# A change to a kernel

A Trainium2 kernel in Tile. Each change is traced through the code before it is run; then its result is given, and at the end why.

## The reference

~~~python
import jax, jax.numpy as jnp
from jax import lax
import numpy as np
D_MODEL = 2048
BATCH = 1
SEQ = 128
DEPTH = 1
DEC_BATCH = 1
DEC_SEQ = 512
PAST_LEN = 128
GRID_W = 64
N_HEADS = 8
QK_NOPE_DIM = 128
ROPE_DIM = 64
V_DIM = 128
KV_RANK = 256
ATTN_W = N_HEADS * V_DIM
CONV_W = D_MODEL - ATTN_W
CONV_K = 3
Q_COLS = N_HEADS * (QK_NOPE_DIM + ROPE_DIM)
IN_COLS = Q_COLS + KV_RANK + ROPE_DIM + 3 * CONV_W
D_FF = -(-8 * D_MODEL // (3 * 256)) * 256
Q_BLOCK = 128
ROPE_THETA = 10000.0
EPS = 1e-6
kernel_name = "hybrid_mla_shortconv_diffusion_step"
def _rms_norm(x, g):
    xf = x.astype(jnp.float32)
    y = xf * lax.rsqrt(jnp.mean(xf * xf, axis=-1, keepdims=True) + EPS)
    return (y * g.astype(jnp.float32)).astype(x.dtype)
def _axial_rope(length):
    rows = length // GRID_W
    row = jnp.repeat(jnp.arange(rows, dtype=jnp.float32), GRID_W)
    col = jnp.tile(jnp.arange(GRID_W, dtype=jnp.float32), rows)
    n_freq = ROPE_DIM // 4
    inv = ROPE_THETA ** (-jnp.arange(n_freq, dtype=jnp.float32) / n_freq)
    ang = jnp.concatenate([row[:, None] * inv, col[:, None] * inv], axis=-1)
    return jnp.cos(ang), jnp.sin(ang)
def _apply_rope(x, cos, sin):
    xf = x.astype(jnp.float32)
    x1, x2 = xf[..., :ROPE_DIM // 2], xf[..., ROPE_DIM // 2:]
    return jnp.concatenate([x1 * cos - x2 * sin, x2 * cos + x1 * sin], axis=-1).astype(x.dtype)
def _decompress(ckv, w_uk, w_uv):
    return (jnp.einsum('blr,rhd->blhd', ckv, w_uk),
            jnp.einsum('blr,rhd->blhd', ckv, w_uv))
def _attention(q_nope, q_rope, k_nope, k_rope, v):
    b, lq, h, _ = q_nope.shape
    nb = lq // Q_BLOCK
    scale = (QK_NOPE_DIM + ROPE_DIM) ** -0.5
    qn = q_nope.reshape(b, nb, Q_BLOCK, h, QK_NOPE_DIM).transpose(1, 0, 2, 3, 4)
    qr = q_rope.reshape(b, nb, Q_BLOCK, h, ROPE_DIM).transpose(1, 0, 2, 3, 4)
    def block(args):
        qn_b, qr_b = args
        s = (jnp.einsum('bqhd,bkhd->bhqk', qn_b, k_nope)
             + jnp.einsum('bqhr,bkr->bhqk', qr_b, k_rope))
        p = jax.nn.softmax(s.astype(jnp.float32) * scale, axis=-1).astype(v.dtype)
        return jnp.einsum('bhqk,bkhd->bqhd', p, v)
    o = lax.map(block, (qn, qr))
    return o.transpose(1, 0, 2, 3, 4).reshape(b, lq, h * V_DIM)
def _short_conv(bg, cg, u, w):
    z = cg * u
    zp = jnp.pad(z, ((0, 0), (1, 1), (0, 0)))
    y = zp[:, :-2] * w[0] + zp[:, 1:-1] * w[1] + zp[:, 2:] * w[2]
    return bg * y
def _layer(x, mod, rope, ctx_ckv, ctx_kr, w_in, g_kv, w_uk, w_uv, w_conv,
           g_attn_out, g_conv_out, w_out, g_norm1, g_norm2, w_gate_up, w_down):
    b, l, _ = x.shape
    shift1, scale1, gate1, shift2, scale2, gate2 = jnp.split(mod, 6, axis=-1)
    h = _rms_norm(x, g_norm1) * (1 + scale1) + shift1
    proj = h @ w_in
    o1 = Q_COLS
    o2 = o1 + KV_RANK
    o3 = o2 + ROPE_DIM
    q, ckv, kr, bg, cg, u = jnp.split(proj, [o1, o2, o3, o3 + CONV_W, o3 + 2 * CONV_W], axis=-1)
    ckv = _rms_norm(ckv, g_kv)
    q = q.reshape(b, l, N_HEADS, QK_NOPE_DIM + ROPE_DIM)
    q_nope, q_rope = q[..., :QK_NOPE_DIM], q[..., QK_NOPE_DIM:]
    k_nope, v = _decompress(ckv, w_uk, w_uv)
    if rope is None:
        k_rope = kr
    else:
        cos, sin = rope
        q_rope = _apply_rope(q_rope, cos[None, :, None, :], sin[None, :, None, :])
        kr_lat = _apply_rope(kr, cos[None], sin[None])
        ck_nope, cv = _decompress(ctx_ckv, w_uk, w_uv)
        k_nope = jnp.concatenate([ck_nope, k_nope], axis=1)
        v = jnp.concatenate([cv, v], axis=1)
        k_rope = jnp.concatenate([ctx_kr, kr_lat], axis=1)
    attn = _attention(q_nope, q_rope, k_nope, k_rope, v)
    conv = _short_conv(bg, cg, u, w_conv)
    mixed = jnp.concatenate([_rms_norm(attn, g_attn_out), _rms_norm(conv, g_conv_out)], axis=-1) @ w_out
    x = x + gate1 * mixed
    h2 = _rms_norm(x, g_norm2) * (1 + scale2) + shift2
    gte, up = jnp.split(h2 @ w_gate_up, 2, axis=-1)
    x = x + gate2 * ((jax.nn.silu(gte) * up) @ w_down)
    return x, ckv, kr
def setup_inputs(seed: int = 0) -> dict:
    key = jax.random.key(seed)
    ks = jax.random.split(key, 24)
    f32 = jnp.float32
    def nrm(k, shape, s=1.0):
        return jax.random.normal(k, shape, f32) * s
    def gain(k, shape):
        return 1.0 + 0.05 * jax.random.normal(k, shape, f32)
    return {
        'x_prompt': nrm(ks[0], (BATCH, SEQ, D_MODEL)),
        'x_sample': nrm(ks[1], (DEC_BATCH, DEC_SEQ, D_MODEL)),
        'cache_ckv': nrm(ks[2], (DEC_BATCH, DEPTH, PAST_LEN, KV_RANK)),
        'cache_krope': nrm(ks[3], (DEC_BATCH, DEPTH, PAST_LEN, ROPE_DIM)),
        'c': nrm(ks[4], (DEC_BATCH, D_MODEL)),
        'c_ctx': nrm(ks[5], (D_MODEL,)),
        'w_ada': nrm(ks[6], (DEPTH, D_MODEL, 6 * D_MODEL), 0.5 * D_MODEL ** -0.5),
        'b_ada': nrm(ks[7], (DEPTH, 6 * D_MODEL), 0.02),
        'g_norm1': gain(ks[8], (DEPTH, D_MODEL)),
        'w_in': nrm(ks[9], (DEPTH, D_MODEL, IN_COLS), D_MODEL ** -0.5),
        'g_kv': gain(ks[10], (DEPTH, KV_RANK)),
        'w_uk': nrm(ks[11], (DEPTH, KV_RANK, N_HEADS, QK_NOPE_DIM), KV_RANK ** -0.5),
        'w_uv': nrm(ks[12], (DEPTH, KV_RANK, N_HEADS, V_DIM), KV_RANK ** -0.5),
        'w_conv': nrm(ks[13], (DEPTH, CONV_K, CONV_W), CONV_K ** -0.5),
        'g_attn_out': gain(ks[14], (DEPTH, ATTN_W)),
        'g_conv_out': gain(ks[15], (DEPTH, CONV_W)),
        'w_out': nrm(ks[16], (DEPTH, D_MODEL, D_MODEL), D_MODEL ** -0.5),
        'g_norm2': gain(ks[17], (DEPTH, D_MODEL)),
        'w_gate_up': nrm(ks[18], (DEPTH, D_MODEL, 2 * D_FF), D_MODEL ** -0.5),
        'w_down': nrm(ks[19], (DEPTH, D_FF, D_MODEL), D_FF ** -0.5),
        'g_final': gain(ks[20], (D_MODEL,)),
    }
def reference(x_prompt, x_sample, cache_ckv, cache_krope, c, c_ctx, w_ada, b_ada, g_norm1,
              w_in, g_kv, w_uk, w_uv, w_conv, g_attn_out, g_conv_out, w_out, g_norm2,
              w_gate_up, w_down, g_final):
    rope = _axial_rope(x_sample.shape[1])
    xp, xs = x_prompt, x_sample
    new_ckv, new_kr = [], []
    for l in range(DEPTH):
        mod_ctx = (jax.nn.silu(c_ctx) @ w_ada[l] + b_ada[l])[None, None, :]
        mod_lat = (jax.nn.silu(c) @ w_ada[l] + b_ada[l])[:, None, :]
        ws = (w_in[l], g_kv[l], w_uk[l], w_uv[l], w_conv[l], g_attn_out[l], g_conv_out[l],
              w_out[l], g_norm1[l], g_norm2[l], w_gate_up[l], w_down[l])
        xp, ckv_l, kr_l = _layer(xp, mod_ctx, None, None, None, *ws)
        new_ckv.append(ckv_l)
        new_kr.append(kr_l)
        xs, _, _ = _layer(xs, mod_lat, rope, cache_ckv[:, l], cache_krope[:, l], *ws)
    y_prompt = _rms_norm(xp, g_final)
    y_sample = _rms_norm(xs, g_final)
    new_ckv_arr = jnp.stack(new_ckv, axis=1)
    new_kr_arr = jnp.stack(new_kr, axis=1)
    return (y_prompt, y_sample, new_ckv_arr, new_kr_arr)
_drawn_inputs = setup_inputs
def setup_inputs(seed=0):
    import zlib
    import numpy as np
    out = dict(_drawn_inputs(seed))
    spreads = {}
    factors = {'cache_krope': 3.351, 'g_attn_out': 5.654, 'g_conv_out': 5.62, 'g_norm2': 4.099}
    for name, (base, spread) in spreads.items():
        noise = np.random.default_rng([zlib.crc32(name.encode()), seed]).standard_normal(out[name].shape)
        drawn = base * np.exp(spread * noise) if base else spread * noise
        out[name] = __import__('jax').numpy.asarray(drawn.astype(out[name].dtype))
    for name, factor in factors.items():
        out[name] = (out[name] * factor).astype(out[name].dtype)
    return out
~~~

## The kernel

This version passes the check below.

~~~python
from contextlib import ExitStack
import numpy as np
import concourse.bacc as bacc
import concourse.bass as bass
import concourse.tile as tile
from concourse import mybir
from concourse.bass_utils import run_bass_kernel_spmd
F32 = mybir.dt.float32
F32R = mybir.dt.float32r
AF = mybir.ActivationFunctionType
ALU = mybir.AluOpType
AX = mybir.AxisListType
P = 128
D = 2048
KT = D // P
NH = 8
NOPE = 128
ROPE = 64
KVR = 256
CW = 1024
DFF = 5632
NMID = DFF // P
CHUNK = 4
NCH = NMID // CHUNK
S = 512
C = 128
QK = NOPE + ROPE
SCALE = QK ** -0.5
EPS = 1e-6
GRID_W = 64
NR, NT = 54, 6
NEARLY = 8
GROUPS = [[0]] + [[k, k + 1] for k in range(1, 15, 2)] + [[15]]
RATES = (1.25, 0.0, 1.0, 1.0, 1.6)
LAG = 1
_OFF = {}
_n = 0
for _name, _w in (("bada", 2 * 96), ("g1", 2 * KT), ("g2", 2 * KT), ("gkv", 2),
                  ("gattn", 8), ("gconv", 8), ("gfin", KT), ("wconv", 24), ("ident", P),
                  ("ctx", 2 * P), ("ctxkr", P), ("sel", 4)):
    _OFF[_name] = (_n, _n + _w)
    _n += _w
NCONST = _n
def build(nc, a):
    with tile.TileContext(nc) as tc, ExitStack() as es:
        pool = es.enter_context(tc.tile_pool(name="sb", bufs=1))
        psum = es.enter_context(tc.tile_pool(name="ps", bufs=1, space=bass.MemoryType.PSUM))
        _emit(nc, tc, pool, psum, a)
class _Halves:
    def __init__(self, t0, t1):
        self.t = (t0, t1)
    def __getitem__(self, key):
        return self.t[key[1]][key[0], key[2]]
def _emit(nc, tc, pool, psum, a):
    V, A, T, G = nc.vector, nc.scalar, nc.tensor, nc.gpsimd
    def R(dtype=F32, shape=(P, 2, 320), name="r"):
        return pool.tile(list(shape), dtype, name=name, tag="R", bufs=NR)
    def T1(dtype=F32, shape=(P, 2, 320), name="t1"):
        return pool.tile(list(shape), dtype, name=name, tag="T1", bufs=NT)
    def T2(dtype=F32, shape=(P, 2, 320), name="t2"):
        return pool.tile(list(shape), dtype, name=name, tag="T2", bufs=NT)
    def tagged(tag, shape, bufs, dtype=F32):
        return pool.tile(list(shape), dtype, name=tag, tag=tag, bufs=bufs)
    def small(shape, name, bufs=2):
        return tagged(name, shape, bufs)
    def psA():
        return psum.tile([P, 2, 512], F32, name="psA", tag="psA", bufs=2)
    def psB():
        return psum.tile([P, 512], F32, name="psB", tag="psB", bufs=4)
    def sam(t):
        return t[:, :, 0:256]
    def pro(t):
        return t[:, :, 256:320]
    def row(t):
        return t[:, :, 0:320]
    def two(ap, n):
        return ap.rearrange("p (j n) -> p j n", j=2)
    PARTS = ((0, sam), (1, pro))
    def last_of(engine):
        return next(i for i in reversed(nc.cur_bb.bb.instructions) if i.engine == engine.engine)
    class after:
        def __init__(self, *ins):
            self.c = [tc.issue_after(i) for i in ins]
        def __enter__(self):
            for c in self.c:
                c.__enter__()
        def __exit__(self, *e):
            for c in self.c:
                c.__exit__(*e)
    def split(hi, lo, src):
        A.copy(hi, src)
        return V.tensor_tensor(lo, src, hi.bitcast(F32), op=ALU.subtract)
    def split_mul(hi, lo, src, s):
        A.mul(hi, src, s)
        V.scalar_tensor_tensor(lo, src, s, hi.bitcast(F32), op0=ALU.mult, op1=ALU.subtract)
    def load(src, shape):
        raw = tagged("wr", shape, 3)
        nc.sync.dma_start(raw, src)
        return raw
    def wsplit(raw):
        hi, lo = tagged("wh", raw.shape, 4, F32R), tagged("wl", raw.shape, 4, F32R)
        newest[V] = split(hi, lo, raw).ins
        background()
        return hi, lo
    def mm3(out, w, x, first, last, n=320, halves=(0, 1)):
        for i, (p, q) in enumerate(((0, 0), (0, 1), (1, 0))):
            for j in halves:
                newest[T] = T.matmul(out[:, j, 0:n], w[p], x[q][:, j, 0:n], start=first and i == 0, stop=last and i == 2).ins
    cc = pool.tile([P, KT, 2], F32, name="cc")
    nc.sync.dma_start(cc, a["cc"])
    const = pool.tile([P, NCONST], F32, name="const")
    def cst(name, *dims):
        lo, hi = _OFF[name]
        ap = const[:, lo:hi]
        if len(dims) == 2:
            ap = ap.rearrange("p (a b) -> p a b", a=dims[0])
        return ap
    ident = cst("ident")
    bada = cst("bada", 96, 2)
    ones = pool.tile([P, P], F32, name="ones")
    G.memset(ones, 1.0)
    eps = pool.tile([P, 1], F32, name="eps")
    G.memset(eps, EPS)
    sc = pool.tile([P, KT, 2], F32, name="sc")
    scp = R(F32, (P, KT, 32))
    G.memset(scp, 0.0)
    A.activation(sc, cc, AF.Silu)
    A.copy(scp[:, :, 0:2], sc)
    mod1 = pool.tile([P, KT, 2, 2], F32, name="mod1")
    mod2 = pool.tile([P, 64, 2], F32, name="mod2")
    def rstd(ssq, width, halves=(0, 1), out=None, wide=False):
        out = out or R()
        v, t = T2(), T1()
        pa = psA() if wide else None
        ps = {j: pa[:, j, 0:320] if wide else psB()[:, 0:320] for j in halves}
        for j in halves:
            T.matmul(ps[j], ones, ssq[:, j, :], start=True, stop=True)
        for j in halves:
            A.activation(t[:, j, :], ps[j], AF.Ln, bias=eps, scale=1.0 / width)
            V.tensor_scalar(v[:, j, :], ps[j], 1.0 / width, EPS, op0=ALU.mult, op1=ALU.add)
        hs = slice(halves[0], halves[-1] + 1)
        vv, tt, oo = v[:, hs, :], t[:, hs, :], out[:, hs, :]
        A.activation(oo, tt, AF.Exp, scale=-0.5)
        V.tensor_tensor(tt, oo, oo, op=ALU.mult)
        V.scalar_tensor_tensor(tt, tt, -0.5, vv, op0=ALU.mult, op1=ALU.mult)
        V.scalar_tensor_tensor(oo, tt, 1.5, oo, op0=ALU.add, op1=ALU.mult)
        return out
    def add_sq(acc, t, first, e=G):
        if first:
            A.activation(acc, t, AF.Square)
        else:
            q = T2()
            qv = q if len(t.shape) == 3 else q[:, 0, :]
            A.activation(qv, t, AF.Square)
            e.tensor_tensor(acc, acc, qv, op=ALU.add)
    def ada1(g):
        pb = psB()
        for q in range(4):
            w = load(a["ada1"][g, q], (P, 4, 256))
            for k in (0, 2):
                for j in range(4):
                    kk = k + j // 2
                    T.matmul(pb[32 * j:32 * j + 32, 0:P], scp[:, 4 * q + kk, :], w[:, kk, (j % 2) * P:(j % 2 + 1) * P],
                             start=q + k == 0, stop=q + k == 5)
        if g == 0:
            nc.sync.dma_start(const, a["const"])
        ev = small([P, 256], "ev", 1)
        A.copy(ev[:, 0:P], pb[:, 0:P])
        T.matmul(pb[:, 256:260], ev[:, 0:P], cst("sel"), start=True, stop=True)
        b = const[:, _OFF["bada"][0]:_OFF["bada"][0] + 64].rearrange("p (s k v) -> p k s v", s=2, v=2)[:, g]
        V.tensor_tensor(mod1[:, g], two(pb[:, 256:260], 2), b, op=ALU.add)
        V.scalar_tensor_tensor(mod1[:, g, 1], mod1[:, g, 1], 1.0, cst("g1", KT, 2)[:, g, :], op0=ALU.add, op1=ALU.mult)
    def ada2(b):
        acc = [tagged("acc", (P, 512), 2) for _ in range(2)]
        for q in range(8):
            w = tagged("aw", (P, 2, 512), 2)
            nc.sync.dma_start(w, a["ada2"][b, q])
            for kk in range(2):
                k = 2 * q + kk
                with after(newest[V]):
                    for v in range(2):
                        if k == 0:
                            V.tensor_scalar(acc[v], w[:, kk], sc[:, k, v:v + 1], None, op0=ALU.mult)
                        else:
                            V.scalar_tensor_tensor(acc[v], w[:, kk], sc[:, k, v:v + 1], acc[v],
                                                   op0=ALU.mult, op1=ALU.add)
                yield
        yield
        yield
        with after(newest[T]):
            pb = psB()
            for v in range(2):
                for j in range(4):
                    T.matmul(pb[32 * j:32 * j + 32, v * P:(v + 1) * P], ones[:, 0:32], acc[v][:, j * P:(j + 1) * P],
                             start=True, stop=True)
            ev = small([P, 256], "ev", 1)
            A.copy(ev, pb[:, 0:256])
        yield
        with after(newest[T]):
            for v in range(2):
                T.transpose(pb[:, 256 + v * P:256 + (v + 1) * P], ev[:, v * P:(v + 1) * P], ident)
            col = pb[:, 256:512].rearrange("p (v j x) -> p j v x", v=2, j=4)[:, :, :, 0]
            fs = slice(4 * b, 4 * b + 4)
            V.tensor_tensor(mod2[:, fs, :], col, bada[:, 32 + 4 * b:36 + 4 * b, :], op=ALU.add)
            if 8 <= b < 12:
                g = cst("g2", KT, 2)[:, 4 * (b - 8):4 * (b - 8) + 4, :]
                V.scalar_tensor_tensor(mod2[:, fs, :], mod2[:, fs, :], 1.0, g, op0=ALU.add, op1=ALU.mult)
    newest = {}
    def ada2_steps():
        prev = iter(())
        for b in (0, 1, 2, 3, 4, 8, 5, 9, 6, 10, 7, 11, 12, 13, 14, 15):
            gen = ada2(b)
            for _ in range(16):
                next(gen)
                next(prev, None)
                yield b
            prev = gen
        for _ in prev:
            yield b
    steps = ada2_steps()
    credit = [0.0, 0.0]
    def background(rate=None):
        credit[0] += credit[1]
        while credit[0] >= 1:
            credit[0] -= 1
            next(steps, None)
    def rest_of_background():
        for _ in steps:
            pass
    def modulate(xk, sh, sc_):
        hi, lo = R(F32R, (P, 2, 322)), R(F32R, (P, 2, 322))
        for v, f in PARTS:
            split_mul(f(hi), f(lo), f(xk), sc_[:, v:v + 1])
        split(hi[:, :, 320:322], lo[:, :, 320:322], sh.unsqueeze(2).broadcast_to([P, 2, 2]))
        return hi, lo
    def scaled(ps, r, out=None):
        t, c2 = out or T1(), small([P, 2], "c2", 4)
        if isinstance(ps, _Halves):
            for j in range(2):
                V.tensor_tensor(t[:, j, :], ps[:, j, 0:320], r[:, j, :], op=ALU.mult)
                V.tensor_copy(c2[:, j:j + 1], ps[:, j, 320:321])
        else:
            V.tensor_tensor(t, row(ps), r, op=ALU.mult)
            V.tensor_copy(c2, ps[:, :, 320])
        return t, c2
    def finish(ps, r, out=None):
        t, c2 = scaled(ps, r)
        o = R() if out is None else None
        for v, f in PARTS:
            A.activation(f(o) if out is None else out[v], f(t), AF.Identity, bias=c2[:, v:v + 1])
        return o
    hs = []
    part = [None] * NEARLY
    ssq = R()
    ada1(0)
    for gi, ks in enumerate(GROUPS):
        ws = {}
        for k in ks:
            x = T1()
            nc.sync.dma_start(x, a["x"][k])
            raw = tagged("aw", (P, NEARLY, P), 2)
            nc.sync.dma_start(raw, a["w_early"][k])
            hs.append(modulate(x, mod1[:, k, 0], mod1[:, k, 1]))
            add_sq(ssq, x, k == 0)
            for i in range(2):
                ws[k, i] = wsplit(raw[:, 4 * i:4 * i + 4, :])
        if gi + 1 < len(GROUPS):
            for k in GROUPS[gi + 1]:
                ada1(k)
        for m in range(NEARLY):
            ps = psA()
            for k in ks:
                mm3(ps, [t[:, m % 4, :] for t in ws[k, m // 4]], hs[k], k == ks[0], k == ks[-1], 322)
            if gi == 0:
                part[m] = R(F32, (P, 2, 322))
                V.tensor_copy(part[m], ps[:, :, 0:322])
            else:
                V.tensor_tensor(part[m], ps[:, :, 0:322], part[m], op=ALU.add)
    r1 = rstd(ssq, D)
    cos, sin = R(F32, (P, 2, 256)), R(F32, (P, 2, 256))
    nc.sync.dma_start(cos, a["rope"][0])
    nc.sync.dma_start(sin, a["rope"][1])
    def rope(p):
        o, t = R(), T2(F32, (P, 2, 256))
        V.tensor_tensor(sam(o), sam(p), cos, op=ALU.mult)
        for q in range(4):
            i, o_ = 32 * q, 32 * (q ^ 1)
            V.tensor_tensor(t[o_:o_ + 32], sam(p)[i:i + 32], sin[i:i + 32], op=ALU.mult)
        V.tensor_tensor(sam(o), sam(o), t, op=ALU.add)
        A.copy(pro(o), pro(p))
        return o
    ckv_h, ckv_l = [R(F32R, (P, 640)) for _ in range(2)], [R(F32R, (P, 640)) for _ in range(2)]
    ckvp = pool.tile([P, 2, C], F32, name="ckvp")
    kr_h, kr_l = R(F32R, (P, 640)), R(F32R, (P, 640))
    krp = [pool.tile([P, C], F32, name=f"krp{i}") for i in range(2)]
    qr, qn = [], []
    def early_ckv():
        ps = [finish(part[i], r1) for i in range(2)]
        q = R()
        add_sq(q, ps[0], True)
        add_sq(q, ps[1], False, V)
        rk = rstd(q, KVR)
        ctx = cst("ctx", 2, P)
        for i in range(2):
            n = T1()
            V.scalar_tensor_tensor(n, ps[i], cst("gkv")[:, i:i + 1], rk, op0=ALU.mult, op1=ALU.mult)
            split(ckv_h[i][:, 0:128], ckv_l[i][:, 0:128], ctx[:, i, :])
            split(two(ckv_h[i][:, 128:640], 256), two(ckv_l[i][:, 128:640], 256), sam(n))
            A.copy(two(ckvp[:, i, :], 64), pro(n))
        nc.scalar.dma_start(a["o_ckv"], ckvp)
    def early_kr():
        ko = rope(finish(part[2], r1))
        split(kr_h[:, 0:128], kr_l[:, 0:128], cst("ctxkr"))
        split(two(kr_h[:, 128:640], 256), two(kr_l[:, 128:640], 256), sam(ko))
        for i in range(2):
            G.memset(krp[i], 0.0)
            A.copy(two(krp[i][64 * i:64 * i + 64, :], 64), pro(ko)[64 * i:64 * i + 64])
        nc.scalar.dma_start(a["o_kr"], krp[0][0:64, :])
    def early_qr():
        qr.append(rope(finish(part[3 + len(qr)], r1)))
    def early_qn():
        qn.append(finish(part[7], r1))
    early = [early_ckv, early_kr, early_qr, early_qr, early_qr, early_qr, early_qn]
    def proj(w, xs, pieces=(0, 1), n=320):
        ps = psA()
        for i in pieces:
            raw = load(w[i], (P, 8, P))
            for kk in range(8):
                if kk % 4 == 0:
                    ws = wsplit(raw[:, kk:kk + 4, :])
                mm3(ps, [t[:, kk % 4, :] for t in ws], xs[8 * (i - pieces[0]) + kk], i == pieces[0] and kk == 0,
                    i == pieces[-1] and kk == 7, n)
        return ps
    def seq(t):
        return two(t[:, 0:S], 256), two(t[:, S:640], 64)
    credit[1] = RATES[0]
    wcv = cst("wconv", 8, 3)
    conv = []
    cssq = R()
    for c in range(8):
        z, y = T2(F32, (P, 640)), T2(F32, (P, 640))
        finish(proj(a["w_rest"][3 * c], hs, n=322), r1, seq(z))
        t, c2 = scaled(proj(a["w_rest"][3 * c + 1], hs, n=322), r1)
        for v, f in PARTS:
            V.scalar_tensor_tensor(seq(z)[v], f(t), c2[:, v:v + 1], seq(z)[v], op0=ALU.add, op1=ALU.mult)
        A.mul(y, z, wcv[:, c, 1:2])
        for lo, hi in ((0, S), (S, 640)):
            V.scalar_tensor_tensor(y[:, lo + 1:hi], z[:, lo:hi - 1], wcv[:, c, 0:1], y[:, lo + 1:hi],
                                   op0=ALU.mult, op1=ALU.add)
            V.scalar_tensor_tensor(y[:, lo:hi - 1], z[:, lo + 1:hi], wcv[:, c, 2:3], y[:, lo:hi - 1],
                                   op0=ALU.mult, op1=ALU.add)
        t, c2 = scaled(proj(a["w_rest"][3 * c + 2], hs, n=322), r1, R())
        for v, f in PARTS:
            V.scalar_tensor_tensor(f(t), f(t), c2[:, v:v + 1], seq(y)[v], op0=ALU.add, op1=ALU.mult)
        conv.append(t)
        if early:
            early.pop(0)()
        add_sq(cssq, t, c == 0)
    for h in range(1, NH):
        qn.append(finish(proj(a["w_rest"][23 + h], hs, n=322), r1))
    del hs
    def kv_pair(pr):
        raw = load(a["w_kv"][pr], (P, 2, 2, 256))
        uk, uv = wsplit(raw[:, 0]), wsplit(raw[:, 1])
        def keys(e):
            cs = slice(e * P, (e + 1) * P)
            ps = psA()
            for r in range(2):
                mm3(ps, [t[:, r, cs] for t in uk], (two(ckv_h[r], 320), two(ckv_l[r], 320)), r == 0, r == 1)
            kh, kl = R(F32R), R(F32R)
            split(kh, kl, row(ps))
            pb = psB()
            for r in range(2):
                T.matmul(pb[:, 0:C], raw[:, 0, r, cs], ckvp[:, r, :], start=r == 0, stop=r == 1)
            kp = small([P, C], "kp")
            A.copy(kp, pb[:, 0:C])
            return kh, kl, kp
        vh, vl = [R(F32R, (P, 5, P)) for _ in range(2)], [R(F32R, (P, 5, P)) for _ in range(2)]
        for t0 in (0, 2, 4):
            n = min(2, 5 - t0)
            pb = psB()
            pv = pb.rearrange("p (t e d) -> p t e d", t=2, e=2)
            for t in range(t0, t0 + n):
                out = pb[:, (t - t0) * 256:(t - t0 + 1) * 256]
                ts = slice(t * P, (t + 1) * P)
                for r in range(2):
                    T.matmul(out, ckv_h[r][:, ts], uv[0][:, r, :], start=r == 0, stop=False)
                    T.matmul(out, ckv_h[r][:, ts], uv[1][:, r, :], start=False, stop=False)
                    T.matmul(out, ckv_l[r][:, ts], uv[0][:, r, :], start=False, stop=r == 1)
            for e in range(2):
                split(vh[e][:, t0:t0 + n, :], vl[e][:, t0:t0 + n, :], pv[:, 0:n, e, :])
        pb = psB()
        for r in range(2):
            T.matmul(pb[:, 0:256], ckvp[:, r, :], raw[:, 1, r, :], start=r == 0, stop=r == 1)
        vp = small([P, 256], "vp")
        A.copy(vp, pb[:, 0:256])
        qp = small([P, C], "qrp")
        A.mul(two(qp, 64), pro(qr[pr]), SCALE)
        return keys, [(vh[e], vl[e], vp[:, e * P:(e + 1) * P]) for e in range(2)], qp
    def q_split(h):
        pr, e = h // 2, h % 2
        qh, ql, qs = R(F32R, (P, S)), R(F32R, (P, S)), R(F32R, (P, S))
        split_mul(two(qh, 256), two(ql, 256), sam(qn[h]), SCALE)
        a0, b0 = 64 * e, 64 * (1 - e)
        split_mul(two(qs[a0:a0 + 64, :], 256), two(qs[b0:b0 + 64, :], 256), sam(qr[pr])[a0:a0 + 64], SCALE)
        qp = small([P, C], "qnp")
        A.mul(two(qp, 64), pro(qn[h]), SCALE)
        return qh, ql, qs, qp
    anchor = []
    def softmax(s, p):
        nm, sm = small([P, 1], "nm", 4), small([P, 1], "sm", 4)
        i = V.tensor_reduce(nm, s, axis=AX.XY if len(s.shape) == 3 else AX.X, op=ALU.max, negate=True)
        anchor[:] = [A.activation(p, s, AF.Exp, bias=nm, accum_out=sm).ins, i.ins]
        V.reciprocal(sm, sm)
        V.tensor_scalar(p, p, sm, None, op0=ALU.mult)
    attn = []
    assq = R()
    def scores(h, k, q, qrp, j):
        kh, kl, kp = k
        qh, ql, qs, qnp = q
        out = []
        for t in (2 * j, 2 * j + 1):
            ts = slice(t * P, (t + 1) * P)
            ps = psA()
            for i, (st, mv) in enumerate(((qh, kh), (qh, kl), (ql, kh), (qs, two(kr_h, 320)), (qs, two(kr_l, 320)))):
                for i2 in range(2):
                    T.matmul(ps[:, i2, 0:320], st[:, ts], mv[:, i2, :], start=i == 0, stop=i == 4)
            p = T1()
            softmax(row(ps), p)
            out.append(p.rearrange("p a b -> p (a b)"))
        if j:
            pb = psB()
            T.matmul(pb[:, 0:C], qnp, kp, start=True, stop=False)
            T.matmul(pb[:, 0:C], qrp, krp[h % 2], start=False, stop=True)
            p = small([P, C], "pp")
            softmax(pb[:, 0:C], p)
            out.append(p)
        return out
    def values(h, v, j, p):
        vh, vl, vp = v
        if j == 0:
            attn.append(R())
        o = attn[h]
        po = psB()
        for k0 in (0, 2, 4):
            n = min(2, 5 - k0)
            pb = psB()
            for k in range(n):
                for t in range(2):
                    T.transpose(pb[:, k * 256 + t * P:k * 256 + (t + 1) * P], p[t][:, (k0 + k) * P:(k0 + k + 1) * P], ident)
            ph, pl = T2(F32R, (P, 2, 256)), T2(F32R, (P, 2, 256))
            split(ph[:, 0:n, :], pl[:, 0:n, :], two(pb, 256)[:, 0:n, :])
            for k in range(n):
                for i, (st, mv) in enumerate(((vh, ph), (vh, pl), (vl, ph))):
                    T.matmul(po[:, 0:256], st[:, k0 + k, :], mv[:, k, :], start=k0 + k == 0 and i == 0,
                             stop=k0 + k == 4 and i == 2)
        A.copy(o[:, j, 0:256], po[:, 0:256])
        if j:
            pb = psB()
            T.transpose(pb[:, 0:C], p[2], ident)
            pt = small([P, C], "pt")
            A.copy(pt, pb[:, 0:C])
            T.matmul(pb[:, 256:256 + C], vp, pt, start=True, stop=True)
            A.copy(pro(o), two(pb[:, 256:256 + C], 64))
            add_sq(assq, o, h == 0)
    def gains(ts, g):
        res = []
        for i, t in enumerate(ts):
            hl = R(F32R), R(F32R)
            split_mul(*hl, t, g[:, i:i + 1])
            res.append(hl)
        return res
    credit[1] = RATES[1]
    kv = kv_pair(0)
    k = kv[0](0)
    with after(last_of(A), last_of(V)):
        q = q_split(0)
    late = []
    todo = []
    for h in range(NH):
        for j in range(2):
            if len(todo) >= LAG:
                values(*todo.pop(0))
            p = scores(h, k, q, kv[2], j)
            todo.append((h, kv[1][h % 2], j, p))
            if h == 5 and j == 1:
                late = list(anchor)
            if j == 0 and h + 1 < NH:
                with after(*anchor):
                    kv2 = kv_pair(h // 2 + 1) if h % 2 else kv
                    k2, q2 = kv2[0]((h + 1) % 2), q_split(h + 1)
        if h + 1 < NH:
            kv, k, q = kv2, k2, q2
    while todo:
        values(*todo.pop(0))
    def add_gated(ps, r, m):
        t = T1()
        V.tensor_tensor(t, row(ps), r, op=ALU.mult)
        for v, f in PARTS:
            V.scalar_tensor_tensor(f(x1[m]), f(t), mod2[:, m, v:v + 1], f(x1[m]), op0=ALU.mult, op1=ALU.add)
    x1 = []
    credit[1] = RATES[2]
    with after(*late):
        rc = rstd(cssq, CW)
        ns = gains(conv, cst("gconv"))
        del conv
        for m in range(KT):
            ps = proj(a["w_out"][m], ns, (0,))
            x1.append(R())
            nc.sync.dma_start(x1[m], a["x"][m])
            add_gated(ps, rc, m)
    with after(last_of(A), last_of(V)):
        ns = gains(attn, cst("gattn"))
    del attn
    ra = rstd(assq, CW)
    ssq = R()
    hs = []
    ps2, raw2, ws2 = [], [], []
    def first_two(k):
        if k == 0:
            ps2.extend(_Halves(psB(), psB()) for _ in range(2))
        if k % 8 == 0:
            raw2[:] = [load(a["w_gu"][m, k // 8], (P, 8, P)) for m in range(2)]
        if k % 4 == 0:
            ws2[:] = [wsplit(t[:, k % 8:k % 8 + 4, :]) for t in raw2]
        for m in range(2):
            mm3(ps2[m], [w[:, k % 4, :] for w in ws2[m]], hs[k], k == 0, k == KT - 1, 322)
    credit[1] = RATES[3]
    for m in range(KT):
        add_gated(proj(a["w_out"][m], ns, (1,)), ra, m)
        add_sq(ssq, x1[m], m == 0, G if m < KT - 2 else V)
        hs.append(modulate(x1[m], mod2[:, 16 + m, :], mod2[:, 32 + m, :]))
        if m >= 8:
            first_two(m - 8)
    for k in range(8, KT):
        first_two(k)
    del ns
    r2 = rstd(ssq, D, wide=True)
    def gate(ps, r=None):
        s = R()
        if r is None:
            A.activation(s, row(ps), AF.Silu)
        else:
            t, c2 = scaled(ps, r)
            for v, f in PARTS:
                A.activation(f(s), f(t), AF.Silu, bias=c2[:, v:v + 1])
        return s
    def up(s, ps, r=None):
        if r is None:
            V.tensor_tensor(s, row(ps), s, op=ALU.mult)
        else:
            t, c2 = scaled(ps, r)
            for v, f in PARTS:
                V.scalar_tensor_tensor(f(s), f(t), c2[:, v:v + 1], f(s), op0=ALU.add, op1=ALU.mult)
        hl = T1(F32R), T2(F32R)
        split(*hl, s)
        return hl
    for k in range(KT):
        xr, h = T1(), T2()
        V.tensor_tensor(xr, x1[k], r2, op=ALU.mult)
        for v, f in PARTS:
            A.activation(f(h), f(xr), AF.Identity, bias=mod2[:, 16 + k, v:v + 1], scale=mod2[:, 32 + k, v:v + 1])
        hs[k] = R(F32R), R(F32R)
        split(*hs[k], h)
    credit[1] = RATES[4]
    mids = [up(gate(ps2[0], r2), ps2[1], r2)]
    del ps2
    def mid(m):
        s = gate(proj(a["w_gu"][2 * m], hs))
        return up(s, proj(a["w_gu"][2 * m + 1], hs))
    def add_down(ps, m, js):
        for v, cs in ((0, slice(0, 256)), (1, slice(256, 320))):
            V.scalar_tensor_tensor(x1[m][:, js, cs], ps[:, :, cs], mod2[:, 48 + m, v:v + 1], x1[m][:, js, cs],
                                   op0=ALU.mult, op1=ALU.add)
    def down(c, mids, mps):
        for mp in mps:
            raw = load(a["w_down"][c, mp], (P, 2, CHUNK, P))
            for e in range(2):
                ps = psA()
                ws = wsplit(raw[:, e])
                for kk in range(CHUNK):
                    mm3(ps, [t[:, kk, :] for t in ws], mids[kk], kk == 0, kk == CHUNK - 1)
                add_down(ps, 2 * mp + e, slice(0, 2))
    for c in range(NCH):
        if c > 0:
            mids = [mid(CHUNK * c)]
            rest_of_background()
            down(c - 1, prev, range(8))
        mids += [mid(CHUNK * c + i) for i in range(1, CHUNK)]
        prev = mids
    ws = []
    for mp in range(8):
        raw = load(a["w_down"][NCH - 1, mp], (P, 2, CHUNK, P))
        for e in range(2):
            hl = [t.rearrange("p a b -> p (a b)")[:, 0:512].rearrange("p (k m) -> p k m", m=P) for t in hs[2 * mp + e]]
            split(*hl, raw[:, e])
            ws.append(hl)
    fssq, rf = R(), R()
    def out_y(m, j):
        o = R(F32, (P, 320), "o")
        V.scalar_tensor_tensor(o, x1[m][:, j, :], cst("gfin")[:, m:m + 1], rf[:, j, :], op0=ALU.mult, op1=ALU.mult)
        nc.sync.dma_start(a["o_y"][m, j], o)
    for j in range(2):
        for m in range(KT):
            pb = psB().unsqueeze(1)
            for kk in range(CHUNK):
                for i, (p, q) in enumerate(((0, 0), (0, 1), (1, 0))):
                    T.matmul(pb[:, 0, 0:320], ws[m][p][:, kk, :], mids[kk][q][:, j, :],
                             start=kk + i == 0, stop=kk == CHUNK - 1 and i == 2)
            add_down(pb, m, slice(j, j + 1))
            add_sq(fssq[:, j, :], x1[m][:, j, :], m == 0, V)
            if j:
                out_y(m, 0)
        rstd(fssq, D, (j,), rf)
    for m in range(KT):
        out_y(m, 1)
def _cols(w, m):
    return np.ascontiguousarray(w.reshape(2, 8, P, m, P).transpose(3, 0, 2, 1, 4))
def _feat(v):
    return v.reshape(-1, P).T
def _select():
    s = np.zeros((P, 4), np.float32)
    for j in range(4):
        for v in range(2):
            s[32 * j + v, 2 * (j % 2) + v] = 1.0
    return s
def _tables():
    rows = S // GRID_W
    row = np.repeat(np.arange(rows, dtype=np.float32), GRID_W)
    col = np.tile(np.arange(GRID_W, dtype=np.float32), rows)
    nf = ROPE // 4
    inv = np.float32(10000.0) ** (-np.arange(nf, dtype=np.float32) / np.float32(nf))
    ang = np.concatenate([row[:, None] * inv, col[:, None] * inv], axis=-1).astype(np.float32)
    cos, sin = np.cos(ang).T, np.sin(ang).T
    return np.ascontiguousarray(np.stack([np.concatenate([cos] * 4), np.concatenate([sin, -sin] * 2)])
                                .reshape(2, P, 2, 256).astype(np.float32))
def _arrays(i):
    i = {k: np.asarray(v) for k, v in i.items()}
    d = {}
    xs, xp = i["x_sample"][0], i["x_prompt"][0]
    x = np.concatenate([xs[:256], xp[:64], xs[256:], xp[64:]])
    d["x"] = np.ascontiguousarray(x.T.reshape(KT, P, 2, 320))
    dup = lambda v: np.repeat(_feat(v)[:, :, None], 2, axis=2).reshape(P, -1)
    ctxT = i["cache_ckv"][0, 0].T
    krT = i["cache_krope"][0, 0].T
    d["const"] = np.ascontiguousarray(np.concatenate([
        dup(i["b_ada"][0]), dup(i["g_norm1"][0]), dup(i["g_norm2"][0]),
        _feat(i["g_kv"][0]), _feat(i["g_attn_out"][0]), _feat(i["g_conv_out"][0]), _feat(i["g_final"]),
        i["w_conv"][0].T.reshape(8, P, 3).transpose(1, 0, 2).reshape(P, -1),
        np.eye(P, dtype=np.float32),
        ctxT.reshape(2, P, P).transpose(1, 0, 2).reshape(P, -1),
        np.concatenate([krT, krT]),
        _select(),
    ], axis=1))
    d["cc"] = np.ascontiguousarray(np.stack([_feat(i["c"][0]), _feat(i["c_ctx"])], axis=2))
    wa = i["w_ada"][0]
    d["ada1"] = np.ascontiguousarray(wa[:, :2 * D].reshape(4, 4, P, 2, KT, P).transpose(4, 0, 2, 1, 3, 5)
                                     .reshape(KT, 4, P, 4, 256))
    d["ada2"] = np.ascontiguousarray(wa[:, 2 * D:].reshape(8, 2, P, 16, 512).transpose(3, 0, 2, 1, 4))
    w = i["w_in"][0]
    o1 = NH * QK
    o2 = o1 + KVR
    o3 = o2 + ROPE
    heads = w[:, :o1].reshape(D, NH, QK)
    kr = w[:, o2:o3]
    early = np.concatenate([w[:, o1:o2], kr, kr, heads[:, :, NOPE:].reshape(D, -1), heads[:, :NEARLY - 7, :NOPE].reshape(D, -1)], axis=1)
    d["w_early"] = np.ascontiguousarray(early.reshape(KT, P, NEARLY, P))
    bg, cg, u = (w[:, o3 + n * CW:o3 + (n + 1) * CW].reshape(D, 8, P) for n in range(3))
    trip = np.stack([u, cg, bg], axis=2).reshape(D, -1)
    d["w_rest"] = _cols(np.concatenate([trip, heads[:, NEARLY - 7:, :NOPE].reshape(D, -1)], axis=1), 39 - NEARLY)
    uk, uv = i["w_uk"][0].reshape(2, P, 4, 256), i["w_uv"][0].reshape(2, P, 4, 256)
    d["w_kv"] = np.ascontiguousarray(np.stack([uk, uv]).transpose(3, 2, 0, 1, 4))
    wo = i["w_out"][0]
    d["w_out"] = _cols(np.concatenate([wo[CW:], wo[:CW]]), KT)
    gu = i["w_gate_up"][0].reshape(D, 2, NMID, P).transpose(0, 2, 1, 3).reshape(D, -1)
    d["w_gu"] = _cols(gu, 2 * NMID)
    d["w_down"] = np.ascontiguousarray(i["w_down"][0].reshape(NCH, CHUNK, P, 8, 2, P).transpose(0, 3, 2, 4, 1, 5))
    d["rope"] = _tables()
    return d
_OUTS = {"o_y": (KT, 2, P, 320), "o_ckv": (P, 2, C), "o_kr": (ROPE, C)}
def kernel(**inputs):
    arrays = _arrays(inputs)
    nc = bacc.Bacc("TRN2", target_bir_lowering=False, num_devices=1, dynamic_dma_scratch_size=1024)
    aps = {n: nc.dram_tensor(n, v.shape, F32, kind="ExternalInput").ap() for n, v in arrays.items()}
    for n, s in _OUTS.items():
        aps[n] = nc.dram_tensor(n, s, F32, kind="ExternalOutput").ap()
    build(nc, aps)
    res = run_bass_kernel_spmd(nc, [arrays], core_ids=[0]).results[0]
    y = res["o_y"].transpose(0, 2, 1, 3).reshape(D, 2, 320)
    ys = np.ascontiguousarray(y[:, :, :256].reshape(D, S).T)[None]
    yp = np.ascontiguousarray(y[:, :, 256:].reshape(D, C).T)[None]
    ckv = np.ascontiguousarray(res["o_ckv"].transpose(2, 1, 0).reshape(C, KVR))[None, None]
    kr = np.ascontiguousarray(res["o_kr"].T)[None, None]
    return yp, ys, ckv, kr
~~~

## The check

Each version is built for the chip and then run in the instruction-level simulator with its race detector on. The run must end, and the outputs must be finite and agree with the reference within bounds. A version can fail by a data race, a semaphore race, a deadlock, NaN or inf, wrong values, a read of memory that it has not written, or a refusal by the build. The simulator fills memory that was never written with NaN and refuses most reads of bytes that still belong to an earlier tile. Tile gives a tile its slot at its first write; tiles of one tag take their slots in the order in which the code first writes them, while other ready work may be reordered; a deadlock over slots is found when the kernel is built.

## Change 1, to the kernel above

~~~diff
--- before.py
+++ after.py
@@ -31,7 +31,7 @@
 NR, NT = 54, 6
 NEARLY = 8
 GROUPS = [[0]] + [[k, k + 1] for k in range(1, 15, 2)] + [[15]]
-RATES = (1.25, 0.0, 1.0, 1.0, 1.6)
+RATES = (1.25, 0.0, 1.0, 0.6, 1.6)
 LAG = 1
 _OFF = {}
 _n = 0
@@ -42,7 +42,7 @@
     _n += _w
 NCONST = _n
 def build(nc, a):
-    with tile.TileContext(nc) as tc, ExitStack() as es:
+    with tile.TileContext(nc, schedule_with_timeline_sim=True) as tc, ExitStack() as es:
         pool = es.enter_context(tc.tile_pool(name="sb", bufs=1))
         psum = es.enter_context(tc.tile_pool(name="ps", bufs=1, space=bass.MemoryType.PSUM))
         _emit(nc, tc, pool, psum, a)
@@ -106,8 +106,12 @@
         for i, (p, q) in enumerate(((0, 0), (0, 1), (1, 0))):
             for j in halves:
                 newest[T] = T.matmul(out[:, j, 0:n], w[p], x[q][:, j, 0:n], start=first and i == 0, stop=last and i == 2).ins
+    def fetch(dst, src):
+        with after(newest[nc.sync]):
+            newest[nc.sync] = nc.sync.dma_start(dst, src).ins
+    newest = {}
     cc = pool.tile([P, KT, 2], F32, name="cc")
-    nc.sync.dma_start(cc, a["cc"])
+    newest[nc.sync] = nc.sync.dma_start(cc, a["cc"]).ins
     const = pool.tile([P, NCONST], F32, name="const")
     def cst(name, *dims):
         lo, hi = _OFF[name]
@@ -156,14 +160,20 @@
     def ada1(g):
         pb = psB()
         for q in range(4):
-            w = load(a["ada1"][g, q], (P, 4, 256))
-            for k in (0, 2):
+            if q % 2:
+                ws = [T2(F32, (P, 2, 256)) for _ in range(2)]
+                for i in range(2):
+                    fetch(ws[i], a["ada1"][g, q, :, 2 * i:2 * i + 2])
+            else:
+                w = tagged("wr", (P, 4, 256), 3)
+                fetch(w, a["ada1"][g, q])
+                ws = [w[:, 0:2], w[:, 2:4]]
+            for i in range(2):
                 for j in range(4):
-                    kk = k + j // 2
-                    T.matmul(pb[32 * j:32 * j + 32, 0:P], scp[:, 4 * q + kk, :], w[:, kk, (j % 2) * P:(j % 2 + 1) * P],
-                             start=q + k == 0, stop=q + k == 5)
+                    T.matmul(pb[32 * j:32 * j + 32, 0:P], scp[:, 4 * q + 2 * i + j // 2, :],
+                             ws[i][:, j // 2, (j % 2) * P:(j % 2 + 1) * P], start=q + i == 0, stop=q + i == 4)
         if g == 0:
-            nc.sync.dma_start(const, a["const"])
+            fetch(const, a["const"])
         ev = small([P, 256], "ev", 1)
         A.copy(ev[:, 0:P], pb[:, 0:P])
         T.matmul(pb[:, 256:260], ev[:, 0:P], cst("sel"), start=True, stop=True)
@@ -205,7 +215,6 @@
             if 8 <= b < 12:
                 g = cst("g2", KT, 2)[:, 4 * (b - 8):4 * (b - 8) + 4, :]
                 V.scalar_tensor_tensor(mod2[:, fs, :], mod2[:, fs, :], 1.0, g, op0=ALU.add, op1=ALU.mult)
-    newest = {}
     def ada2_steps():
         prev = iter(())
         for b in (0, 1, 2, 3, 4, 8, 5, 9, 6, 10, 7, 11, 12, 13, 14, 15):
@@ -257,9 +266,9 @@
         ws = {}
         for k in ks:
             x = T1()
-            nc.sync.dma_start(x, a["x"][k])
+            fetch(x, a["x"][k])
             raw = tagged("aw", (P, NEARLY, P), 2)
-            nc.sync.dma_start(raw, a["w_early"][k])
+            fetch(raw, a["w_early"][k])
             hs.append(modulate(x, mod1[:, k, 0], mod1[:, k, 1]))
             add_sq(ssq, x, k == 0)
             for i in range(2):
@@ -359,6 +368,7 @@
     for h in range(1, NH):
         qn.append(finish(proj(a["w_rest"][23 + h], hs, n=322), r1))
     del hs
+    rc = rstd(cssq, CW, out=cssq)
     def kv_pair(pr):
         raw = load(a["w_kv"][pr], (P, 2, 2, 256))
         uk, uv = wsplit(raw[:, 0]), wsplit(raw[:, 1])
@@ -465,9 +475,9 @@
             add_sq(assq, o, h == 0)
     def gains(ts, g):
         res = []
-        for i, t in enumerate(ts):
+        while ts:
             hl = R(F32R), R(F32R)
-            split_mul(*hl, t, g[:, i:i + 1])
+            split_mul(*hl, ts.pop(0), g[:, len(res):len(res) + 1])
             res.append(hl)
         return res
     credit[1] = RATES[1]
@@ -479,11 +489,11 @@
     todo = []
     for h in range(NH):
         for j in range(2):
-            if len(todo) >= LAG:
-                values(*todo.pop(0))
             p = scores(h, k, q, kv[2], j)
             todo.append((h, kv[1][h % 2], j, p))
-            if h == 5 and j == 1:
+            if len(todo) > LAG:
+                values(*todo.pop(0))
+            if h == 5 and j == 0:
                 late = list(anchor)
             if j == 0 and h + 1 < NH:
                 with after(*anchor):
@@ -501,7 +511,6 @@
     x1 = []
     credit[1] = RATES[2]
     with after(*late):
-        rc = rstd(cssq, CW)
         ns = gains(conv, cst("gconv"))
         del conv
         for m in range(KT):
@@ -512,7 +521,7 @@
     with after(last_of(A), last_of(V)):
         ns = gains(attn, cst("gattn"))
     del attn
-    ra = rstd(assq, CW)
+    ra = rstd(assq, CW, out=assq)
     ssq = R()
     hs = []
     ps2, raw2, ws2 = [], [], []
@@ -555,23 +564,16 @@
         hl = T1(F32R), T2(F32R)
         split(*hl, s)
         return hl
-    for k in range(KT):
-        xr, h = T1(), T2()
-        V.tensor_tensor(xr, x1[k], r2, op=ALU.mult)
-        for v, f in PARTS:
-            A.activation(f(h), f(xr), AF.Identity, bias=mod2[:, 16 + k, v:v + 1], scale=mod2[:, 32 + k, v:v + 1])
-        hs[k] = R(F32R), R(F32R)
-        split(*hs[k], h)
     credit[1] = RATES[4]
     mids = [up(gate(ps2[0], r2), ps2[1], r2)]
     del ps2
-    def mid(m):
-        s = gate(proj(a["w_gu"][2 * m], hs))
-        return up(s, proj(a["w_gu"][2 * m + 1], hs))
-    def add_down(ps, m, js):
-        for v, cs in ((0, slice(0, 256)), (1, slice(256, 320))):
-            V.scalar_tensor_tensor(x1[m][:, js, cs], ps[:, :, cs], mod2[:, 48 + m, v:v + 1], x1[m][:, js, cs],
-                                   op0=ALU.mult, op1=ALU.add)
+    def mid(m, r=None):
+        n = 320 if r is None else 322
+        s = gate(proj(a["w_gu"][2 * m], hs, n=n), r)
+        return up(s, proj(a["w_gu"][2 * m + 1], hs, n=n), r)
+    def add_down(ps, m):
+        for v, f in PARTS:
+            V.scalar_tensor_tensor(f(x1[m]), f(ps), mod2[:, 48 + m, v:v + 1], f(x1[m]), op0=ALU.mult, op1=ALU.add)
     def down(c, mids, mps):
         for mp in mps:
             raw = load(a["w_down"][c, mp], (P, 2, CHUNK, P))
@@ -580,11 +582,21 @@
                 ws = wsplit(raw[:, e])
                 for kk in range(CHUNK):
                     mm3(ps, [t[:, kk, :] for t in ws], mids[kk], kk == 0, kk == CHUNK - 1)
-                add_down(ps, 2 * mp + e, slice(0, 2))
-    for c in range(NCH):
-        if c > 0:
+                add_down(ps, 2 * mp + e)
+    mids += [mid(i, r2) for i in range(1, CHUNK)]
+    prev, mids = mids, [mid(CHUNK, r2)]
+    rest_of_background()
+    down(0, prev, range(8))
+    for k in range(KT):
+        xr, h = T1(), T2()
+        V.tensor_tensor(xr, x1[k], r2, op=ALU.mult)
+        for v, f in PARTS:
+            A.activation(f(h), f(xr), AF.Identity, bias=mod2[:, 16 + k, v:v + 1], scale=mod2[:, 32 + k, v:v + 1])
+        hs[k] = R(F32R), R(F32R)
+        split(*hs[k], h)
+    for c in range(1, NCH):
+        if c > 1:
             mids = [mid(CHUNK * c)]
-            rest_of_background()
             down(c - 1, prev, range(8))
         mids += [mid(CHUNK * c + i) for i in range(1, CHUNK)]
         prev = mids
@@ -595,25 +607,60 @@
             hl = [t.rearrange("p a b -> p (a b)")[:, 0:512].rearrange("p (k m) -> p k m", m=P) for t in hs[2 * mp + e]]
             split(*hl, raw[:, e])
             ws.append(hl)
-    fssq, rf = R(), R()
-    def out_y(m, j):
-        o = R(F32, (P, 320), "o")
-        V.scalar_tensor_tensor(o, x1[m][:, j, :], cst("gfin")[:, m:m + 1], rf[:, j, :], op0=ALU.mult, op1=ALU.mult)
-        nc.sync.dma_start(a["o_y"][m, j], o)
-    for j in range(2):
+    def rstd_tokens(ssq, n):
+        ps, c = psB(), n // P
+        v, t, y = (small([P, 3], s)[:, 0:c] for s in ("rv", "rt", "ry"))
+        col = ps[:, n:n + c]
+        for i in range(c):
+            T.matmul(col[:, i:i + 1], ssq[:, i * P:(i + 1) * P], ones[:, 0:1], start=True, stop=True)
+        A.activation(t, col, AF.Sqrt, bias=eps, scale=1.0 / D)
+        V.tensor_scalar(v, col, 1.0 / D, EPS, op0=ALU.mult, op1=ALU.add)
+        V.reciprocal(y, t)
+        V.tensor_tensor(t, y, y, op=ALU.mult)
+        V.scalar_tensor_tensor(t, t, -0.5, v, op0=ALU.mult, op1=ALU.mult)
+        V.scalar_tensor_tensor(y, t, 1.5, y, op0=ALU.add, op1=ALU.mult)
+        for i in range(c):
+            T.matmul(ps[:, i * P:(i + 1) * P], y[:, i:i + 1].broadcast_to([P, P]), ident, start=True, stop=True)
+        return ps[:, 0:n]
+    def out_y(ms, cs, n, off, rf):
+        o = R(F32, (P, len(ms), n), "o")
+        for i, m in enumerate(ms):
+            V.scalar_tensor_tensor(two(o[:, i], n // 2), x1[m][:, :, cs], cst("gfin")[:, m:m + 1], two(rf, n // 2),
+                                   op0=ALU.mult, op1=ALU.mult)
+        nc.sync.dma_start(a["o_y"][:, ms[0]:ms[-1] + 1, off:off + n], o)
+    rf = None
+    for c0, c1, off in ((128, 320, 0), (0, 128, 384)):
+        n = 2 * (c1 - c0)
+        fssq = R(F32, (P, n))
         for m in range(KT):
-            pb = psB().unsqueeze(1)
+            pb = psB()
             for kk in range(CHUNK):
                 for i, (p, q) in enumerate(((0, 0), (0, 1), (1, 0))):
-                    T.matmul(pb[:, 0, 0:320], ws[m][p][:, kk, :], mids[kk][q][:, j, :],
+                    T.matmul(two(pb[:, 0:n], n // 2), ws[m][p][:, kk, :], mids[kk][q][:, :, c0:c1],
                              start=kk + i == 0, stop=kk == CHUNK - 1 and i == 2)
-            add_down(pb, m, slice(j, j + 1))
-            add_sq(fssq[:, j, :], x1[m][:, j, :], m == 0, V)
-            if j:
-                out_y(m, 0)
-        rstd(fssq, D, (j,), rf)
-    for m in range(KT):
-        out_y(m, 1)
+            newest[T] = last_of(T)
+            for v, lo, hi in ((0, c0, min(c1, 256)), (1, 256, c1)):
+                if lo < hi:
+                    xo = x1[m][:, :, lo:hi]
+                    V.scalar_tensor_tensor(xo, two(pb[:, 0:n], n // 2)[:, :, lo - c0:hi - c0], mod2[:, 48 + m, v:v + 1], xo,
+                                           op0=ALU.mult, op1=ALU.add)
+            sq = two(fssq if m == 0 else T2(F32, (P, n)), n // 2)
+            A.activation(sq, x1[m][:, :, c0:c1], AF.Square)
+            newest[V] = last_of(V)
+            if m:
+                e = V if m > KT - 3 else G
+                e.tensor_tensor(two(fssq, n // 2), two(fssq, n // 2), sq, op=ALU.add)
+            if off and m == 2:
+                with after(newest[T]):
+                    rf = rstd_tokens(last, 384)
+            if off and m >= 4:
+                with after(newest[V]):
+                    for i in range((m - 4) * 4 // 3, (m - 3) * 4 // 3):
+                        out_y([i], slice(128, 320), 384, 0, rf)
+        last = fssq
+    rf = rstd_tokens(last, 256)
+    for ms in ([0], [1], [2, 3], [4, 5], [6, 7], [8, 9], [10, 11], [12, 13], [14], [15]):
+        out_y(ms, slice(0, 128), 256, 384, rf)
 def _cols(w, m):
     return np.ascontiguousarray(w.reshape(2, 8, P, m, P).transpose(3, 0, 2, 1, 4))
 def _feat(v):
@@ -677,7 +724,7 @@
     d["w_down"] = np.ascontiguousarray(i["w_down"][0].reshape(NCH, CHUNK, P, 8, 2, P).transpose(0, 3, 2, 4, 1, 5))
     d["rope"] = _tables()
     return d
-_OUTS = {"o_y": (KT, 2, P, 320), "o_ckv": (P, 2, C), "o_kr": (ROPE, C)}
+_OUTS = {"o_y": (P, KT, S + C), "o_ckv": (P, 2, C), "o_kr": (ROPE, C)}
 def kernel(**inputs):
     arrays = _arrays(inputs)
     nc = bacc.Bacc("TRN2", target_bir_lowering=False, num_devices=1, dynamic_dma_scratch_size=1024)
@@ -686,9 +733,10 @@
         aps[n] = nc.dram_tensor(n, s, F32, kind="ExternalOutput").ap()
     build(nc, aps)
     res = run_bass_kernel_spmd(nc, [arrays], core_ids=[0]).results[0]
-    y = res["o_y"].transpose(0, 2, 1, 3).reshape(D, 2, 320)
-    ys = np.ascontiguousarray(y[:, :, :256].reshape(D, S).T)[None]
-    yp = np.ascontiguousarray(y[:, :, 256:].reshape(D, C).T)[None]
+    y = res["o_y"].transpose(1, 0, 2).reshape(D, S + C)
+    a, b = y[:, :384].reshape(D, 2, 192), y[:, 384:].reshape(D, 2, P)
+    ys = np.ascontiguousarray(np.concatenate([b, a[:, :, :P]], axis=2).reshape(D, S).T)[None]
+    yp = np.ascontiguousarray(a[:, :, P:].reshape(D, C).T)[None]
     ckv = np.ascontiguousarray(res["o_ckv"].transpose(2, 1, 0).reshape(C, KVR))[None, None]
     kr = np.ascontiguousarray(res["o_kr"].T)[None, None]
     return yp, ys, ckv, kr
~~~

### Trace

**Step 1. The hunks in order.**
- `RATES[3]` goes from 1.0 to 0.6, slowing background `ada2`.
- `TileContext` gets `schedule_with_timeline_sim=True`.
- `fetch` chains DMAs on `nc.sync`, and `newest` moves up.
- `ada1` loads odd `q` into two T2 tiles instead of one "wr" tile.
- `rc` is computed before `kv_pair`, in place in `cssq`; `ra` is in place in `assq`.
- `gains` pops its list.
- In the head loop `scores` comes before `values`, and `late` is taken at h=5, j=0.
- The MLP runs chunk 0 with `r2` applied after the matmul. `down(0, ...)` follows, then the loop rebuilding `hs`, then chunks 1 to 10.
- The tail splits columns as 128:320 and 0:128. It has new `rstd_tokens`, small tags rv, rt, ry, and an `o_y` of (P, KT, 640).

**Step 2. Does 0.6 still write `mod2` before it is read?** Block number idx in the order list finishes after 16(idx+1)+4 calls of `next(steps)`. The 24 conv projections and 7 `qn` projections make 31×4=124 `wsplit` calls, times 1.25 = 155 steps. The first half of `w_out` adds 32, giving 187. `modulate` at m=12 needs b=7 and b=11 (idx 10 and 11), that is 196 steps. By then 13×2 calls plus 2 from `first_two(0)` have run, and 28×0.6=16.8 makes 203. At m=8, 164 are needed and 187 are past. Columns 48 and up are finished by `rest_of_background()`, which stands before `down(0, prev, range(8))`. The order holds.

**Step 3. `ada1` and `fetch`.** For (q,i)=(0,0) `start` is true. The last pair, (3,1), gives q+i=4, so `stop` is true. The index `4 * q + 2 * i + j // 2` equals the old 4q+kk, and `ws[i][:, j // 2]` is the same weight row. Could the DMA chain wait in a circle? Each `ada1` takes 4 of 6 T2 slots, all freed by its own matmuls. `x`, "aw" and "wr" are requested in code order and consumed by instructions traced before the next request needing their slot. `newest[nc.sync]` is set by the `cc` load before the first `fetch`. No cycle appears.

**Step 4. Attention order.** At (0,0) `scores` puts one entry in `todo`. At (0,1) it makes two, then `values` pops (0,0). At most four `p` tiles are live in tag T1, which has 6 slots. "pp" is taken only at j=1, and head h's is read at (h+1,0), before the next one but one is needed. `attn[h]` is still allocated after head h+1's keys and queries, so the order of tag R is unchanged. The `late` anchor is merely earlier, which loosens the edges.

**Step 5. In-place `rstd` and `gains`.** The matmuls read `ssq` into PSUM before `A.activation(oo, tt, AF.Exp, scale=-0.5)` overwrites it; Tile orders that write after the read. `len(res)` equals the old `i`, since the append comes last. R use drops.

**Step 6. MLP, slots and shapes.** `mid(m, r2)` uses n=322 on `hs` tiles of width 322, and `scaled` takes the shift sums from `ps[:, :, 320]`. T1 peaks at 4 `mids`, the `t` in `up` and the new `hl`, that is 6 of 6, once `gate`'s `t` has been released. R holds 16 `x1`, 32 `hs`, `r2` and a transient `s`, at most 51 or so of 54. New `hs[k]` tiles reuse slots of old ones whose last readers, the matmuls of `mid(CHUNK, r2)`, are already traced.

**Step 7. MLP, values: is `x1` still the pre-MLP residual when `hs` is rebuilt?** The order of the lines is `mids += [mid(i, r2) ...]`, `prev, mids = mids, [mid(CHUNK, r2)]`, `rest_of_background()`, `down(0, prev, range(8))`, and then `for k in range(KT): ... V.tensor_tensor(xr, x1[k], r2, op=ALU.mult)`. `down` calls `add_down(ps, 2 * mp + e)` for all 16 values, and `add_down` writes `f(x1[m])` in place: x1 += mod2[48+m]·ps.

Take k=0: `down` with mp=0, e=0 has already added the first four of 44 hidden blocks to `x1[0]`. The read of `x1[0]` follows that write, and Tile keeps this read-after-write, so the altered value is certain on every schedule. The same holds for k=7 and k=15. `r2` still belongs to the unaltered x1.

The reference computes `h2` once from x before `x + gate2 * (...)`. Here blocks 0 to 4 see the right `h2`, while blocks 5 to 43 see (x + gate2·partial)·r2. In the earlier version the rebuild loop stood before every `down`. No line saves the old x1.

**Step 8. Is the error small enough to hide?** `g_norm2` is scaled by 4.099, so gate and up values are about 4 and their silu products several units. The down projection preserves that scale, and 4 of 44 blocks give roughly 0.3 of its root mean square, a couple of units. `gate2` has a spread of about 0.3. The disturbance is thus some tenths against an x1 of one or two units, then passes through 39 of 44 blocks. That is far above rounding, and finite.

**Step 9. Tail.** `rstd_tokens` puts columns at 384:387 or 256:258 inside one 512-column bank. `A` and `V` read them before the broadcasts into 0:n; a later `start` clears bits, not data, as the Trainium skill's PSUM page states. For n=384, `out_y` covers i=0 to 15 over m=4 to 15. The host splits (D,2,192) and (D,2,128) consistently. `scalar_tensor_tensor` has one PSUM tensor input, `rf`, which is allowed. `G` touches only SBUF.

**Step 10. Space.** In bytes per partition, tag by tag: R 54×2592=139968, T1 and T2 30720, wr 12288, wh and wl 16384, aw 8192, acc 4096, single tiles about 6950, small tags about 8580. The sum is about 227200. The limit is about 229376−1024=228352. The three new tags add 6×32=192, so it fits narrowly.

**Step 11. Weighing.** Slots, PSUM and write-before-read close on the printed lines. What `schedule_with_timeline_sim` does inside the builder is not shown. The certain fault is step 7: the run should end with finite outputs, and `y_prompt` and `y_sample` should be wrong because `hs` is rebuilt from an `x1` that already holds chunk 0.

Verdict before the run: it gives wrong values (chance of passing: 4 in 100).

### Result

The version gave wrong values.

~~~text
output 0 (1, 128, 2048): relative error 6.069e-01 (under 2e-2 is asked for); farthest at (0, 47, 1824): 0.9071018099784851 for -6.358648300170898
output 1 (1, 512, 2048): relative error 6.341e-01 (under 2e-2 is asked for); farthest at (0, 172, 839): 3.007002830505371 for -5.567601680755615
output 2 (1, 1, 128, 256): relative error 5.666e-07 (under 2e-2 is asked for); farthest at (0, 0, 73, 21): 0.32883360981941223 for 0.3288309872150421
output 3 (1, 1, 128, 64): relative error 5.682e-07 (under 2e-2 is asked for); farthest at (0, 0, 92, 27): -3.1404531002044678 for -3.140455961227417
~~~

## Trying a fix

Step 7 found it: `hs` is rebuilt from an `x1` that already holds chunk 0. The 6.069e-01 belongs to output 0, `y_prompt`, and 6.341e-01 to output 1, `y_sample`; outputs 2 and 3 never read it. Moving `down(0, prev, range(8))` below the rebuild keeps everything else.

~~~diff
--- before.py
+++ after.py
@@ -587,5 +587,4 @@
     prev, mids = mids, [mid(CHUNK, r2)]
     rest_of_background()
-    down(0, prev, range(8))
     for k in range(KT):
         xr, h = T1(), T2()
@@ -595,4 +594,5 @@
         hs[k] = R(F32R), R(F32R)
         split(*hs[k], h)
+    down(0, prev, range(8))
     for c in range(1, NCH):
         if c > 1:
~~~

Every rebuild read of `x1[k]` now precedes the first `add_down`, so blocks 5 to 43 get the right `h2`. The risk is slots: four `prev` and one `mids` pair hold 5 of 6 in T1 and T2, while `xr` and `h` take the sixth. `down` uses neither tag nor R, so first-write order stands. A value fault in the new tail could still have been hidden, but its indices and host split agree. Chance of passing: 90 in 100.

The patched version passed the check.

The pass confirms that the late rebuild was the only fault the check could see; slots and the new tail held too. The patch cures it, though the patched version was not run on a chip. It gives up tracing `down(0, ...)` ahead of the rebuild. Dropping the rebuild loop and passing `r2` to every later `mid` should also keep the values right, since the `hs` tiles from `modulate` were made before the first `add_down`; this was not run. With the rebuild kept, passing `r2` would scale twice and read columns 320 and 321, which the rebuilt tiles do not have. "`down` uses neither tag nor R" is false: it reads `mids` from T1 and T2 and updates `x1` in R, but first-writes no tile there.

## Why change 1 failed

The deciding rule comes from the code: the in-place write precedes the read in program order, and Tile keeps that dependency. The reference forms `h2` once, before the MLP's addition. In the kernel before change 1 the whole rebuild loop stood before every `down`. A chip would compute the same wrong values (not run).

The trace in hindsight. Step 7 decided it, and the pass bears it out.

Step 8 is too low. "several units" for the silu products: gate and up each have a spread near 4, so the product is about 12. "a couple of units" is then about 3.5, and "some tenths", after a gate near 0.3, is about 1. The conclusion stands.

Step 10's limit of 229376−1024 is a guess from `dynamic_dma_scratch_size=1024`; its sum recounts to about 227200. The finished runs show that the space, the slots and `schedule_with_timeline_sim=True` let the build through. The counts of 196 against 203 steps in step 2 recount correctly, and the patched version's pass bears out step 9's reading of the tail.

To carry over. When a block that derives operands from a tensor is moved past code that updates that tensor in place, check for each tile whether the derivation needs the old value; if it does, it must read the tile before the first update or read a saved copy.
